# A change to a kernel

A Trainium2 kernel in Tile. Each change is traced through the code before it is run; then its result is given, and at the end why.

## The inputs

From the reference program:

~~~python
D_MODEL = 1024
BATCH = 1
SEQ = 1024
DEPTH = 2
HEAD_DIM = 64
DIFF_HEADS = D_MODEL // (4 * HEAD_DIM)
FOX_HEADS = D_MODEL // (2 * HEAD_DIM)
DIFF_QK = DIFF_HEADS * 2 * HEAD_DIM
DIFF_V = DIFF_HEADS * 2 * HEAD_DIM
FOX_QK = FOX_HEADS * HEAD_DIM
FOX_V = FOX_HEADS * HEAD_DIM
ATTN_IN_SPLIT = (DIFF_QK, DIFF_QK, DIFF_V, FOX_QK, FOX_QK, FOX_V, FOX_HEADS)
ATTN_IN_WIDTH = sum(ATTN_IN_SPLIT)
ATTN_OUT_WIDTH = DIFF_V + FOX_V
Q_BLOCK = 128
FORGET_BIAS_INIT = 3.0
RNN_BLOCK_W = 128
RNN_WIDTH = (4 * D_MODEL // 3) // RNN_BLOCK_W * RNN_BLOCK_W
RNN_BLOCKS = RNN_WIDTH // RNN_BLOCK_W
CONV_WIDTH = 4
RG_C = 8.0
D_FF = 4 * D_MODEL
PLE_DIM = 256
N_ATTN_LAYERS = (DEPTH + 1) // 2
N_REC_LAYERS = DEPTH // 2
NORM_EPS = 1e-6
SUBLN_EPS = 1e-5
kernel_name = "hybrid_diff_fox_rglru_block"
~~~

The reference program's inputs, by name, type and shape:

~~~text
x: float32 [1, 1024, 1024]
p: float32 [2, 1, 1024, 256]
ln_mix_pre: float32 [2, 1024]
ln_mix_post: float32 [2, 1024]
ln_mlp_pre: float32 [2, 1024]
ln_mlp_post: float32 [2, 1024]
mlp_w_up: float32 [2, 1024, 4096]
mlp_w_down: float32 [2, 4096, 1024]
ple_w_proj: float32 [2, 256, 1024]
ple_norm: float32 [2, 1024]
ple_w_gate: float32 [2, 1024, 1024]
attn_w_in: float32 [1, 1024, 3080]
attn_b_forget: float32 [1, 8]
attn_w_out: float32 [1, 1024, 1024]
diff_lambda_q1: float32 [1, 64]
diff_lambda_k1: float32 [1, 64]
diff_lambda_q2: float32 [1, 64]
diff_lambda_k2: float32 [1, 64]
diff_subln: float32 [1, 128]
rec_w_in: float32 [1, 1024, 2560]
rec_conv_w: float32 [1, 4, 1280]
rec_conv_b: float32 [1, 1280]
rec_wx: float32 [1, 10, 128, 128]
rec_bx: float32 [1, 1280]
rec_wa: float32 [1, 10, 128, 128]
rec_ba: float32 [1, 1280]
rec_a_param: float32 [1, 1280]
rec_w_out: float32 [1, 1280, 1024]
~~~

## The kernel

This version passes the check below.

~~~python
import math
from contextlib import ExitStack
import concourse.bass as bass
import concourse.tile as tile
from concourse import bass_utils, mybir
from concourse.masks import make_identity
from concourse._compat import with_exitstack
F32 = mybir.dt.float32
F32R = mybir.dt.float32r
BF16 = mybir.dt.bfloat16
AF = mybir.ActivationFunctionType
ALU = mybir.AluOpType
PSUM = bass.MemoryType.PSUM
DRAM = bass.MemoryType.DRAM
P = 128
S = 1024
D = 1024
NT = S // P
KB = D // P
HD = 64
DH = 4
FH = 8
PD = 256
FF = 4096
RW = 1280
RB = RW // P
EPS = 1e-6
SUB_EPS = 1e-5
LAM_INIT = 0.8 - 0.6 * math.exp(-0.3 * 0)
NEG = -1.0e30
BIG = 3.0e38
WE = 1056
@with_exitstack
def tile_hybrid_trunk(
    ctx: ExitStack,
    tc: tile.TileContext,
    x, p, ln_mix_pre, ln_mix_post, ln_mlp_pre, ln_mlp_post, mlp_w_up, mlp_w_down,
    ple_w_proj, ple_norm, ple_w_gate, attn_w_in, attn_b_forget, attn_w_out,
    diff_lambda_q1, diff_lambda_k1, diff_lambda_q2, diff_lambda_k2, diff_subln,
    rec_w_in, rec_conv_w, rec_conv_b, rec_wx, rec_bx, rec_wa, rec_ba,
    rec_a_param, rec_w_out,
    out,
    stop_after=None,
):
    nc = tc.nc
    def f32(ap):
        return ap.bitcast(F32)
    const = ctx.enter_context(tc.tile_pool(name="const", bufs=1))
    dram = ctx.enter_context(tc.tile_pool(name="dram", bufs=1, space=DRAM))
    upool = ctx.enter_context(tc.tile_pool(name="upool", bufs=1))
    wpool = ctx.enter_context(tc.tile_pool(name="wpool", bufs=3))
    ps = ctx.enter_context(tc.tile_pool(name="ps", bufs=2, space=PSUM))
    ident = const.tile([P, P], F32, name="ident")
    make_identity(nc, ident)
    nhalf = const.tile([P, 1], F32, name="nhalf")
    nc.vector.memset(nhalf, -0.5)
    onesm = const.tile([P, P], F32, name="onesm")
    nc.vector.memset(onesm, 1.0 / P)
    one1 = const.tile([P, 1], F32, name="one1")
    nc.vector.memset(one1, 1.0)
    u_h = [upool.tile([P, KB, 512], F32R, name=f"uh{t}") for t in range(2)]
    u_l = [upool.tile([P, KB, 512], F32R, name=f"ul{t}") for t in range(2)]
    hD = [dram.tile([P, D], F32, name=f"hD{t}") for t in range(NT)]
    eD = [[dram.tile([P, D], F32, name=f"eD{l}_{t}") for t in range(NT)] for l in range(2)]
    def mm_bank(i=0):
        return ps.tile([P, 512], F32, name="mm" if i % 2 == 0 else "tp")
    def split(dst_h, dst_l, src):
        nc.scalar.copy(out=dst_h, in_=src)
        nc.vector.tensor_tensor(out=dst_l, in0=src, in1=f32(dst_h), op=ALU.subtract)
    class W:
        pass
    wslots = [(wpool, "wA", 3)] * 3
    wcount = [0]
    def stage(src, a, n):
        raw = wpool.tile([P, WE], F32, name="wraw", bufs=2)
        pool, tag, nb = wslots[wcount[0] % len(wslots)]
        wcount[0] += 1
        wh = pool.tile([P, WE], F32R, name=tag + "h", bufs=nb)
        wl = pool.tile([P, WE], F32R, name=tag + "l", bufs=nb)
        tot = a * n
        nc.sync.dma_start(out=raw[:, :tot].rearrange("p (a n) -> p a n", n=n), in_=src)
        split(wh[:, :tot], wl[:, :tot], raw[:, :tot])
        w = W()
        w.h = wh[:, :tot].rearrange("p (a n) -> p a n", n=n)
        w.l = wl[:, :tot].rearrange("p (a n) -> p a n", n=n)
        return w
    def stage_k(wap, k0, nk, c0, ncol):
        src = wap[k0 * P:(k0 + nk) * P, c0:c0 + ncol].rearrange("(k q) c -> q k c", q=P)
        return stage(src, nk, ncol)
    def stage_row(wap, r0):
        return stage_k(wap, r0, 1, 0, D)
    def mm3(dst, lh, ll, rh, rl, start, stop):
        nc.tensor.matmul(dst, lh, rh, start=start, stop=False)
        nc.tensor.matmul(dst, lh, rl, start=False, stop=False)
        nc.tensor.matmul(dst, ll, rh, start=False, stop=stop)
    def feat_group(dst, w, th):
        for kb in range(KB):
            mm3(dst, w.h[:, kb, :], w.l[:, kb, :], u_h[th][:, kb, :], u_l[th][:, kb, :],
                kb == 0, kb == KB - 1)
    def tok_group(dst, tb, pick, nkb=KB, lhs=None):
        th, j = divmod(tb, 4)
        sl = slice(j * P, (j + 1) * P)
        for kb in range(nkb):
            if kb < KB:
                lh, ll = u_h[th][:, kb, sl], u_l[th][:, kb, sl]
            else:
                lh, ll = lhs(kb, th, sl)
            rh, rl = pick(kb)
            mm3(dst, lh, ll, rh, rl, kb == 0, kb == nkb - 1)
    def rms(small, junk, src, n=D, eps=EPS):
        ss = small.tile([P, 1], F32, name="ss", bufs=4)
        nc.scalar.activation(out=junk, in_=src, func=AF.Square, accum_out=ss)
        ms = small.tile([P, 1], F32, name="ms", bufs=4)
        nc.gpsimd.tensor_scalar(out=ms, in0=ss, scalar1=1.0 / n, scalar2=eps,
                                op0=ALU.mult, op1=ALU.add)
        rs = small.tile([P, 1], F32, name="rs", bufs=4)
        nc.gpsimd.tensor_tensor(out=rs, in0=ms, in1=nhalf, op=ALU.pow)
        return rs
    def scale_gain(dst, src, rs, g):
        nc.vector.scalar_tensor_tensor(out=dst, in0=src, scalar=rs, in1=g,
                                       op0=ALU.mult, op1=ALU.mult)
    def to_u(tb, n):
        th, j = divmod(tb, 4)
        for hf in range(2):
            tp = ps.tile([P, 512], F32, name="tp")
            for q in range(4):
                kb = hf * 4 + q
                nc.tensor.transpose(tp[:, q * P:(q + 1) * P], n[:, kb * P:(kb + 1) * P], ident)
            dh = u_h[th][:, hf * 4:(hf + 1) * 4, j * P:(j + 1) * P]
            dl = u_l[th][:, hf * 4:(hf + 1) * 4, j * P:(j + 1) * P]
            split(dh, dl, tp.rearrange("p (k t) -> p k t", t=P))
    pend = []
    def to_u_later(tb, n):
        pend.append((tb, n))
    def need_u(tbs):
        todo = [q for q in pend if q[0] in tbs]
        pend[:] = [q for q in pend if q[0] not in tbs]
        for tb, n in todo:
            to_u(tb, n)
    def bcast_row(dst, row):
        nc.sync.dma_start(out=dst, in_=row.broadcast_to(list(dst.shape)))
    def log_sigmoid(dst, z, work, nm):
        shp = list(z.shape)
        def t(n):
            return work.tile(shp, F32, name=f"{nm}_{n}")
        az, e, d, t1, t2, acc = t("az"), t("e"), t("d"), t("t1"), t("t2"), t("acc")
        nc.vector.scalar_tensor_tensor(out=az, in0=z, scalar=-1.0, in1=z, op0=ALU.mult, op1=ALU.max)
        nc.scalar.activation(out=e, in_=az, func=AF.Exp, scale=-1.0)
        nc.vector.tensor_scalar(out=d, in0=e, scalar1=2.0, scalar2=None, op0=ALU.add)
        nc.vector.reciprocal(out=d, in_=d)
        nc.vector.tensor_tensor(out=t1, in0=e, in1=d, op=ALU.mult)
        nc.vector.tensor_tensor(out=t2, in0=t1, in1=t1, op=ALU.mult)
        nc.vector.memset(acc, 1.0 / 17.0)
        for k in range(15, 0, -2):
            nc.vector.tensor_tensor(out=acc, in0=acc, in1=t2, op=ALU.mult)
            nc.vector.tensor_scalar(out=acc, in0=acc, scalar1=1.0 / k, scalar2=None, op0=ALU.add)
        nc.vector.tensor_tensor(out=acc, in0=acc, in1=t1, op=ALU.mult)
        nc.vector.tensor_scalar(out=d, in0=z, scalar1=0.0, scalar2=None, op0=ALU.min)
        nc.vector.scalar_tensor_tensor(out=dst, in0=acc, scalar=-2.0, in1=d, op0=ALU.mult, op1=ALU.add)
    cols = const.tile([P, 81], F32, name="cols")
    lsp = const.tile([P, RB], F32, name="lsp")
    nlsp = const.tile([P, RB], F32, name="nlsp")
    bfg = const.tile([P, FH], F32, name="bfg")
    neglam = const.tile([P, 1], F32, name="neglam")
    CW, CB, BX, BA, AP_, SUB = 0, 40, 50, 60, 70, 80
    def setup_small(work):
        rows = work.tile([81, P], F32, name="rows")
        nc.sync.dma_start(out=rows[0:40, :], in_=rec_conv_w[0].rearrange("j (n q) -> (j n) q", q=P))
        for off, ap in ((CB, rec_conv_b), (BX, rec_bx), (BA, rec_ba), (AP_, rec_a_param)):
            nc.sync.dma_start(out=rows[off:off + RB, :], in_=ap[0].rearrange("(n q) -> n q", q=P))
        nc.sync.dma_start(out=rows[80:81, :], in_=diff_subln)
        tp = ps.tile([P, 512], F32, name="tp")
        nc.tensor.transpose(tp[:, 0:81], rows, ident[0:81, 0:81])
        nc.scalar.copy(out=cols, in_=tp[:, 0:81])
        log_sigmoid(lsp, cols[:, AP_:AP_ + RB], work, "la")
        nc.vector.tensor_scalar(out=lsp, in0=lsp, scalar1=8.0, scalar2=None, op0=ALU.mult)
        nc.vector.tensor_scalar(out=nlsp, in0=lsp, scalar1=-1.0, scalar2=None, op0=ALU.mult)
        nc.vector.tensor_scalar(out=cols[:, SUB:SUB + 1], in0=cols[:, SUB:SUB + 1],
                                scalar1=1.0 - LAM_INIT, scalar2=None, op0=ALU.mult)
        bcast_row(bfg, attn_b_forget)
        lv = work.tile([P, 4, HD], F32, name="lv")
        for i, ap in enumerate((diff_lambda_q1, diff_lambda_k1, diff_lambda_q2, diff_lambda_k2)):
            bcast_row(lv[:, i, :], ap)
        ls = work.tile([P, 2], F32, name="ls")
        pr = work.tile([P, HD], F32, name="pr")
        for i in range(2):
            nc.vector.tensor_tensor_reduce(out=pr, in0=lv[:, 2 * i, :], in1=lv[:, 2 * i + 1, :],
                                           scale=1.0, scalar=0.0, op0=ALU.mult, op1=ALU.add,
                                           accum_out=ls[:, i:i + 1])
        nc.scalar.activation(out=ls, in_=ls, func=AF.Exp)
        nc.vector.tensor_tensor(out=neglam, in0=ls[:, 1:2], in1=ls[:, 0:1], op=ALU.subtract)
        nc.vector.tensor_scalar(out=neglam, in0=neglam, scalar1=-LAM_INIT, scalar2=None, op0=ALU.add)
    def ple_setup(layer, work, pt_tag=("pt", 2), ph_tag="pth_", pl_tag="ptl_", hl_bufs=2, e_tag=("erow", 2)):
        wt, g_ = [], []
        def one(tb):
            if not wt:
                raw = wpool.tile([P, WE], F32, name="wraw", bufs=2)
                g_.append(raw[:, 0:D])
                bcast_row(g_[0], ple_norm[layer:layer + 1, :])
                wt.extend(stage_row(ple_w_proj[layer], r) for r in range(2))
            pt = work.tile([P, PD], F32, name=pt_tag[0], bufs=pt_tag[1])
            nc.sync.dma_start(out=pt, in_=p[layer, 0, tb * P:(tb + 1) * P, :])
            tp = ps.tile([P, 512], F32, name="tp")
            for q in range(2):
                nc.tensor.transpose(tp[:, q * P:(q + 1) * P], pt[:, q * P:(q + 1) * P], ident)
            ph = work.tile([P, PD], F32R, name=ph_tag, bufs=hl_bufs)
            pl = work.tile([P, PD], F32R, name=pl_tag, bufs=hl_bufs)
            split(ph, pl, tp[:, 0:PD])
            acc = ps.tile([P, D], F32, name="sc")
            for nh in range(2):
                cs = slice(nh * 512, (nh + 1) * 512)
                for k in range(2):
                    ks = slice(k * P, (k + 1) * P)
                    mm3(acc[:, cs], ph[:, ks], pl[:, ks], wt[k].h[:, 0, cs], wt[k].l[:, 0, cs],
                        k == 0, k == 1)
            e = work.tile([P, D], F32, name=e_tag[0], bufs=e_tag[1])
            rs = rms(work, e, acc)
            scale_gain(e, acc, rs, g_[0])
            nc.sync.dma_start(out=eD[layer][tb], in_=e)
        return one
    def mixer_attention():
        qD = [dram.tile([P, S], F32, name=f"qD{b}") for b in range(8)]
        kD = [dram.tile([P, S], F32, name=f"kD{b}") for b in range(8)]
        vD = [dram.tile([S, 256], F32, name=f"vD{b}") for b in range(4)]
        oD = [dram.tile([P, S], F32, name=f"oD{b}") for b in range(8)]
        offs = [P * (q * (q + 1)) // 2 for q in range(NT + 1)]
        frD = dram.tile([FH, offs[NT]], F32, name="frD")
        w_in = attn_w_in[0]
        with ExitStack() as cx:
            at = cx.enter_context(tc.tile_pool(name="at", bufs=1))
            zt = at.tile([P, NT, FH], F32, name="zt")
            def feat_tile(c0, dst, scale):
                ws = []
                def group(th):
                    if not ws:
                        ws.append(stage_k(w_in, 0, KB, c0, P))
                    acc = mm_bank()
                    need_u(range(th * 4, th * 4 + 4))
                    feat_group(acc, ws[0], th)
                    st = at.tile([P, 512], F32, name="st", bufs=2)
                    nc.scalar.mul(out=st, in_=acc, mul=scale)
                    nc.sync.dma_start(out=dst[:, th * 512:(th + 1) * 512], in_=st)
                return [lambda th=th: group(th) for th in range(2)]
            def tok_chunk(c0, dst, extra=0):
                n = 256 + extra
                ws = []
                def group(tb):
                    if not ws:
                        ws.extend(stage_k(w_in, 4 * i, 4, c0, n) for i in range(2))
                    acc = mm_bank()
                    need_u([tb])
                    tok_group(acc[:, 0:n], tb,
                              lambda kb: (ws[kb // 4].h[:, kb % 4, :], ws[kb // 4].l[:, kb % 4, :]))
                    st = at.tile([P, 512], F32, name="st", bufs=2)
                    nc.scalar.copy(out=st[:, 0:256], in_=acc[:, 0:256])
                    nc.sync.dma_start(out=dst[tb * P:(tb + 1) * P, :], in_=st[:, 0:256])
                    if extra:
                        nc.vector.tensor_tensor(out=zt[:, tb, :], in0=acc[:, 256:n], in1=bfg, op=ALU.add)
                return [lambda tb=tb: group(tb) for tb in range(NT)]
            def load_dup(src, m):
                d = at.tile([P, S], F32, name="dup", bufs=3)
                for hf in range(2):
                    nc.sync.dma_start(out=d[hf * HD:(hf + 1) * HD, :], in_=src[m * HD:(m + 1) * HD, :])
                return d
            def load_map(blk, m):
                kd = load_dup(kD[blk], m)
                kh = at.tile([P, S], F32R, name="kh", bufs=3)
                kl = at.tile([P, S], F32R, name="kl", bufs=3)
                nc.scalar.copy(out=kh, in_=kd)
                nc.gpsimd.tensor_tensor(out=kl, in0=kd, in1=f32(kh), op=ALU.subtract)
                qd = load_dup(qD[blk], m)
                qs = at.tile([P, S], F32R, name="qs", bufs=3)
                nc.scalar.copy(out=qs, in_=qd)
                nc.gpsimd.tensor_tensor(out=qs[HD:P, :], in0=qd[HD:P, :], in1=f32(qs[HD:P, :]),
                                        op=ALU.subtract)
                return kh, kl, qs
            def load_v(c, c0):
                vr = at.tile([P, NT, P], F32, name="dup", bufs=3)
                nc.sync.dma_start(out=vr, in_=vD[c].rearrange("(k q) e -> q k e", q=P)[:, :, c0:c0 + P])
                return vr
            def softmax(mp, qb, bias):
                kh, kl, qs = mp
                w = (qb + 1) * P
                sps = ps.tile([P, D], F32, name="sc")
                ql = qs[:, qb * P:(qb + 1) * P]
                for c0 in range(0, w, 512):
                    c1 = min(w, c0 + 512)
                    nc.tensor.matmul(sps[:, c0:c1], ql, kh[:, c0:c1], start=True, stop=False)
                    nc.tensor.matmul(sps[:, c0:c1], ql, kl[:, c0:c1], start=False, stop=True)
                sn = at.tile([P, S], F32, name="sn", bufs=5)
                nm = at.tile([P, 1], F32, name="nm", bufs=6)
                nc.vector.tensor_tensor_reduce(out=sn[:, :w], in0=sps[:, :w], in1=bias, scale=-1.0,
                                               scalar=BIG, op0=ALU.add, op1=ALU.min, accum_out=nm)
                z = at.tile([P, 1], F32, name="z", bufs=6)
                nc.scalar.activation(out=sn[:, :w], in_=sn[:, :w], func=AF.Exp, scale=-1.0,
                                     bias=nm, accum_out=z)
                r = at.tile([P, 1], F32, name="r", bufs=6)
                nc.vector.reciprocal(out=r, in_=z)
                return sn, r
            def attend(g, prob, av, terms):
                def turn(i):
                    tp = ps.tile([P, 512], F32, name="tp")
                    n = 512 if i < g else 384
                    blocks = [(2 * i, 0, 0), (2 * i, 1, 1), (2 * i + 1, 0, 2), (2 * i + 1, 1, 3)]
                    if i == g:
                        blocks = [(2 * i, 0, 0), (2 * i, 1, 1), (2 * i + 1, 1, 2)]
                    for kb, j, pos in blocks:
                        nc.tensor.transpose(tp[:, pos * P:(pos + 1) * P],
                                            prob[j][:, kb * P:(kb + 1) * P], ident)
                    th = at.tile([P, 512], F32R, name="pth", bufs=3)
                    tl = at.tile([P, 512], F32R, name="ptl", bufs=3)
                    split(th[:, :n], tl[:, :n], tp[:, :n])
                    return th, tl
                def product(i, pt):
                    for kk in range(2):
                        kb = 2 * i + kk
                        full = not (i == g and kk == 1)
                        rc = slice(kk * 256, kk * 256 + (256 if full else P))
                        oc = slice(0, 256) if full else slice(P, 256)
                        for t, (lh, which) in enumerate(terms):
                            nc.tensor.matmul(av[:, oc], lh[:, kb, :], pt[which][:, rc],
                                             start=(kb == 0 and t == 0),
                                             stop=(kb == 2 * g + 1 and t == len(terms) - 1))
                prev = turn(0)
                for i in range(1, g + 1):
                    cur = turn(i)
                    product(i - 1, prev)
                    prev = cur
                product(g, prev)
            class Diff:
                def __init__(self, h):
                    self.h = h
                def load(self):
                    h = self.h
                    self.bias = at.tile([P, S], F32, name="bias", bufs=2)
                    slope = 2.0 ** (-8.0 * (h + 1) / DH)
                    nc.gpsimd.iota(self.bias, pattern=[[1, S]], base=-(S - P), channel_multiplier=-1,
                                   allow_small_or_imprecise_dtypes=True)
                    nc.vector.tensor_scalar(out=self.bias, in0=self.bias, scalar1=slope, scalar2=None,
                                            op0=ALU.mult)
                    nc.gpsimd.affine_select(out=self.bias, in_=self.bias, pattern=[[-1, S]],
                                            compare_op=ALU.is_ge, fill=NEG, base=S - P,
                                            channel_multiplier=1)
                    self.mp = [load_map(h, m) for m in range(2)]
                    vr = load_v(h // 2, (h % 2) * P)
                    self.vh = at.tile([P, NT, P], F32R, name="vh")
                    self.vl = at.tile([P, NT, P], F32R, name="vl")
                    split(self.vh, self.vl, vr)
                def scores(self, g):
                    prob = []
                    for j in range(2):
                        qb = 2 * g + j
                        w = (qb + 1) * P
                        b = self.bias[:, S - w:S]
                        p0, r0 = softmax(self.mp[0], qb, b)
                        p1, r1 = softmax(self.mp[1], qb, b)
                        c1 = at.tile([P, 1], F32, name="c1", bufs=4)
                        nc.vector.tensor_tensor(out=c1, in0=r1, in1=neglam, op=ALU.mult)
                        nc.scalar.mul(out=p0[:, :w], in_=p0[:, :w], mul=r0)
                        nc.vector.scalar_tensor_tensor(out=p0[:, :w], in0=p1[:, :w], scalar=c1,
                                                       in1=p0[:, :w], op0=ALU.mult, op1=ALU.add)
                        prob.append(p0)
                    return prob
                def values(self, g, prob):
                    h = self.h
                    av = mm_bank()[:, 0:256]
                    attend(g, prob, av, [(self.vh, 0), (self.vh, 1), (self.vl, 0)])
                    o = at.tile([P, 256], F32, name="ot", bufs=2)
                    nc.scalar.copy(out=o, in_=av)
                    def norm():
                        tq = ps.tile([P, 512], F32, name="tp")
                        for j in range(2):
                            nc.tensor.transpose(tq[:, j * P:(j + 1) * P], o[:, j * P:(j + 1) * P], ident)
                        oq = at.tile([P, 256], F32, name="oq", bufs=2)
                        for j in range(2):
                            js = slice(j * P, (j + 1) * P)
                            rs = rms(at, oq[:, js], tq[:, js], n=P, eps=SUB_EPS)
                            nc.vector.tensor_scalar(out=oq[:, js], in0=tq[:, js], scalar1=rs, scalar2=None,
                                                    op0=ALU.mult)
                        def back():
                            tb_ = ps.tile([P, 512], F32, name="tp")
                            for j in range(2):
                                nc.tensor.transpose(tb_[:, j * P:(j + 1) * P], oq[:, j * P:(j + 1) * P], ident)
                            of = at.tile([P, 256], F32, name="of", bufs=2)
                            nc.scalar.mul(out=of, in_=tb_[:, 0:256], mul=cols[:, SUB:SUB + 1])
                            nc.sync.dma_start(out=oD[h][:, g * 256:(g + 1) * 256], in_=of)
                        later.append(back)
                    later.append(norm)
            class Fox:
                def __init__(self, h, direct):
                    self.h, self.direct = h, direct
                def load(self):
                    pr, s = divmod(self.h, 2)
                    self.pr, self.s = pr, s
                    self.mn, self.lw = ((slice(0, HD), slice(HD, P)) if s == 0 else
                                        (slice(HD, P), slice(0, HD)))
                    self.mp = load_map(4 + pr, s)
                    vr = load_v(2 + pr // 2, (pr % 2) * P)
                    self.vs = at.tile([P, NT, P], F32R, name="vh" if s == 0 else "vl")
                    split(self.vs[:, :, self.mn], self.vs[:, :, self.lw], vr[:, :, s * HD:(s + 1) * HD])
                def scores(self, g):
                    prob = []
                    for j in range(2):
                        qb = 2 * g + j
                        w = (qb + 1) * P
                        b = at.tile([P, S], F32, name="bias", bufs=2)
                        nc.sync.dma_start(out=b[:, :w],
                                          in_=frD[self.h:self.h + 1, offs[qb]:offs[qb] + w].broadcast_to([P, w]))
                        nc.gpsimd.affine_select(out=b[:, w - P:w], in_=b[:, w - P:w], pattern=[[-1, P]],
                                                compare_op=ALU.is_ge, fill=NEG, base=0,
                                                channel_multiplier=1)
                        pq, r = softmax(self.mp, qb, b[:, :w])
                        nc.vector.tensor_scalar(out=pq[:, :w], in0=pq[:, :w], scalar1=r, scalar2=None,
                                                op0=ALU.mult)
                        prob.append(pq)
                    return prob
                def values(self, g, prob):
                    mn, lw = self.mn, self.lw
                    av = mm_bank()[:, 0:256]
                    attend(g, prob, av, [(self.vs, 0), (self.vs, 1)])
                    tmp = at.tile([P, 256], F32, name="ot", bufs=2)
                    nc.scalar.copy(out=tmp[mn, :], in_=av[lw, :])
                    o = at.tile([P, 256], F32, name="of", bufs=2)
                    nc.vector.tensor_tensor(out=o[mn, :], in0=av[mn, :], in1=tmp[mn, :], op=ALU.add)
                    if self.direct:
                        th, cc = divmod(g, 2)
                        cs = slice(cc * 256, (cc + 1) * 256)
                        split(u_h[th][mn, 4 + self.pr, cs], u_l[th][mn, 4 + self.pr, cs], o[mn, :])
                    else:
                        nc.sync.dma_start(out=oD[4 + self.pr][mn, g * 256:(g + 1) * 256], in_=o[mn, :])
            def forget_bias():
                lf = at.tile([P, NT, FH], F32, name="lf")
                log_sigmoid(lf, zt, at, "lf")
                fr = at.tile([P, S], F32, name="dup", bufs=3)
                tp = ps.tile([P, D], F32, name="sc")
                for tb in range(NT):
                    nc.tensor.transpose(tp[0:FH, tb * P:(tb + 1) * P], lf[:, tb, :], ident)
                nc.scalar.copy(out=fr[0:FH, :], in_=tp[0:FH, :])
                cum = at.tile([P, S], F32, name="dup", bufs=3)
                nc.vector.tensor_tensor_scan(out=cum[0:FH, :], data0=one1[0:FH, :].to_broadcast([FH, S]),
                                             data1=fr[0:FH, :], initial=0.0, op0=ALU.mult, op1=ALU.add)
                for qb in range(NT):
                    w = (qb + 1) * P
                    rel = at.tile([P, S], F32, name="sn", bufs=5)
                    nc.vector.tensor_scalar(out=rel[0:FH, :w], in0=cum[0:FH, :w], scalar1=-1.0,
                                            scalar2=cum[0:FH, qb * P:qb * P + 1], op0=ALU.mult, op1=ALU.add)
                    nc.sync.dma_start(out=frD[:, offs[qb]:offs[qb] + w], in_=rel[0:FH, :w])
            def reload():
                for b in (0, 1, 2, 3, 6, 7, 4):
                    t = at.tile([P, S], F32, name="dup", bufs=3)
                    nc.sync.dma_start(out=t, in_=oD[b])
                    for th in range(2):
                        cs = slice(th * 512, (th + 1) * 512)
                        split(u_h[th][:, b, :], u_l[th][:, b, :], t[:, cs])
            def feats(blk):
                c = blk * P if blk < 4 else 1536 + (blk - 4) * P
                return feat_tile(c, qD[blk], HD ** -0.5), feat_tile(c + 512, kD[blk], 1.0)
            order = [0, 1, 2, 3, 6, 7, 4, 5]
            heads = {b: [Diff(b)] if b < 4 else [Fox(2 * (b - 4) + s, b == 5) for s in range(2)]
                     for b in order}
            vchunk = {0: (1024, 0, 0), 2: (1280, 1, 0), 6: (2816, 3, FH), 4: (2560, 2, 0)}
            def block_work(blk):
                q, k = feats(blk)
                w = q + k
                if blk in vchunk:
                    c0, i, ex = vchunk[blk]
                    v = tok_chunk(c0, vD[i], extra=ex)
                    w = (v + [forget_bias] + w) if ex else (w + v)
                return w
            q, k = feats(0)
            c0, i, ex = vchunk[0]
            for f in [q[0], k[0], q[1], k[1]] + tok_chunk(c0, vD[i]):
                f()
            ple = ple_setup(0, at, ("st", 2), "pth", "ptl", 3, ("dup", 3))
            work_of = {b: block_work(order[n + 1]) if n + 1 < len(order) else
                       [lambda tb=tb: ple(tb) for tb in range(NT)] for n, b in enumerate(order)}
            units = [(b, hd, g) for b in order for hd in heads[b] for g in range(4)]
            left = {b: len([1 for u in units if u[0] == b]) for b in order}
            later = []
            loaded = set()
            def ensure(hd):
                if id(hd) not in loaded:
                    loaded.add(id(hd))
                    hd.load()
            ensure(units[0][1])
            probs = {0: units[0][1].scores(0)}
            for i, (blk, hd, g) in enumerate(units):
                work = work_of[blk]
                def fill(frac):
                    k = math.ceil(len(work) / max(1, left[blk] - 1) * frac)
                    for _ in range(min(k, len(work))):
                        work.pop(0)()
                if left[blk] == 1:
                    fill(1e9)
                if i + 1 < len(units):
                    _, nhd, ng = units[i + 1]
                    ensure(nhd)
                    probs[i + 1] = nhd.scores(ng)
                fill(0.5)
                run, later[:] = later[:], []
                for f in run:
                    f()
                hd.values(g, probs.pop(i))
                fill(1.0)
                left[blk] -= 1
                if blk == 5 and left[blk] == 7:
                    reload()
    def mixer_recurrent(hyD):
        w_in = rec_w_in[0]
        HALO = 3
        with ExitStack() as cx:
            rp = cx.enter_context(tc.tile_pool(name="rp", bufs=1))
            g1 = ple_setup(1, rp)
            def col(off, n):
                return cols[:, off + n:off + n + 1]
            for c in range(RB // 2):
                blks = (2 * c, 2 * c + 1)
                ys, xcs, xhs, gxs, gas, a_s = {}, {}, {}, {}, {}, {}
                wxr = {n: stage_k(w_in, 0, KB, RW + n * P, P) for n in blks}
                xrs = {n: rp.tile([P, HALO + S], F32, name="xr", bufs=2) for n in blks}
                order = [(n, th) for th in range(2) for n in blks] if c == 0 else \
                        [(n, th) for n in blks for th in range(2)]
                for n, th in order:
                    if th == 0:
                        nc.vector.memset(xrs[n][:, 0:HALO], 0.0)
                    need_u(range(th * 4, th * 4 + 4))
                    acc = mm_bank(th)
                    feat_group(acc, wxr[n], th)
                    nc.scalar.copy(out=xrs[n][:, HALO + th * 512:HALO + (th + 1) * 512], in_=acc)
                for n in blks:
                    xr = xrs[n]
                    xc = rp.tile([P, S], F32, name="xc", bufs=2)
                    nc.scalar.activation(out=xc, in_=xr[:, HALO:HALO + S], func=AF.Identity,
                                         scale=col(CW + 3 * RB, n), bias=col(CB, n))
                    for j in range(3):
                        nc.vector.scalar_tensor_tensor(out=xc, in0=xr[:, j:j + S], scalar=col(CW + j * RB, n),
                                                       in1=xc, op0=ALU.mult, op1=ALU.add)
                    xcs[n] = xc
                    xh = rp.tile([P, S], F32R, name="xh", bufs=2)
                    xl = rp.tile([P, S], F32R, name="xl", bufs=2)
                    split(xh, xl, xc)
                    xhs[n] = (xh, xl)
                for n in blks:
                    w = stage_k(w_in, 0, KB, n * P, P)
                    y = rp.tile([P, S], F32, name="y", bufs=3)
                    for th in range(2):
                        acc = mm_bank(th)
                        feat_group(acc, w, th)
                        nc.scalar.activation(out=y[:, th * 512:(th + 1) * 512], in_=acc,
                                             func=AF.Gelu_apprx_tanh)
                    ys[n] = y
                    wg = wpool.tile([P, WE], F32, name="wraw", bufs=2)
                    nc.sync.dma_start(out=wg[:, 0:P], in_=rec_wx[0, n])
                    nc.sync.dma_start(out=wg[:, P:2 * P], in_=rec_wa[0, n])
                    wgh = rp.tile([P, 2 * P], F32R, name="wgh", bufs=2)
                    wgl = rp.tile([P, 2 * P], F32R, name="wgl", bufs=2)
                    split(wgh, wgl, wg[:, 0:2 * P])
                    gx = rp.tile([P, S], F32, name="gx", bufs=3)
                    ga = rp.tile([P, S], F32, name="ga", bufs=2)
                    xh, xl = xhs[n]
                    for i, (dst, boff) in enumerate(((gx, BX), (ga, BA))):
                        acc = ps.tile([P, D], F32, name="sc")
                        ks = slice(i * P, (i + 1) * P)
                        for th in range(2):
                            cs = slice(th * 512, (th + 1) * 512)
                            mm3(acc[:, cs], wgh[:, ks], wgl[:, ks], xh[:, cs], xl[:, cs], True, True)
                        nc.scalar.activation(out=dst, in_=acc, func=AF.Sigmoid, bias=col(boff, n))
                    gxs[n], gas[n] = gx, ga
                for n in blks:
                    a = rp.tile([P, S], F32, name="a", bufs=2)
                    nc.scalar.activation(out=a, in_=gas[n], func=AF.Exp, scale=lsp[:, n:n + 1])
                    nc.scalar.activation(out=gas[n], in_=gas[n], func=AF.Tanh, scale=nlsp[:, n:n + 1])
                    a_s[n] = a
                    m2 = rp.tile([P, S], F32, name="m2", bufs=1)
                    nc.scalar.activation(out=m2, in_=a, func=AF.Square)
                    nc.vector.scalar_tensor_tensor(out=gas[n], in0=m2, scalar=1.0, in1=gas[n],
                                                   op0=ALU.add, op1=ALU.mult)
                    nc.vector.tensor_tensor(out=gxs[n], in0=gxs[n], in1=xcs[n], op=ALU.mult)
                for n in blks:
                    nc.scalar.activation(out=gas[n], in_=gas[n], func=AF.Sqrt)
                    nc.vector.memset(gas[n][:, 0:1], 1.0)
                    nc.vector.tensor_tensor(out=gxs[n], in0=gxs[n], in1=gas[n], op=ALU.mult)
                    hs = rp.tile([P, S], F32, name="hs", bufs=2)
                    nc.vector.tensor_tensor_scan(out=hs, data0=a_s[n], data1=gxs[n], initial=0.0,
                                                 op0=ALU.mult, op1=ALU.add)
                    nc.vector.tensor_tensor(out=hs, in0=hs, in1=ys[n], op=ALU.mult)
                    nc.sync.dma_start(out=hyD[n], in_=hs)
            for tb in range(NT):
                g1(tb)
    class Main:
        def __init__(self, mp):
            self.mp = mp
            self.acc = [mp.tile([P, D], F32, name=f"acc{t}") for t in range(NT)]
            wslots.extend([(mp, "wB", 2)] * 2)
        def gain(self, row):
            g = self.mp.tile([P, D], F32, name="gain", bufs=2)
            bcast_row(g, row)
            return g
        def hrow(self, src=None):
            t = self.mp.tile([P, D], F32, name="hrow", bufs=4)
            if src is not None:
                nc.sync.dma_start(out=t, in_=src)
            return t
        def post(self, tb, g, src):
            h = self.hrow(src)
            junk = self.mp.tile([P, 512], F32, name="r", bufs=2).bitcast(BF16)
            a = self.acc[tb]
            rs = rms(self.mp, junk, a)
            scale_gain(a, a, rs, g)
            nc.vector.tensor_tensor(out=h, in0=h, in1=a, op=ALU.add)
            return h
        def pre(self, tb, g, h):
            a = self.acc[tb]
            rs = rms(self.mp, a, h)
            scale_gain(a, h, rs, g)
            to_u_later(tb, a)
        def tok_product(self, wap, nkb, evac, lhs=None):
            for nh in range(2):
                w = [stage_k(wap, 2 * i, 2, nh * 512, 512) for i in range(nkb // 2)]
                for tb in range(NT):
                    acc = mm_bank(tb)
                    if nh == 0:
                        need_u([tb])
                    tok_group(acc, tb, lambda kb: (w[kb // 2].h[:, kb % 2, :], w[kb // 2].l[:, kb % 2, :]),
                              nkb, lhs)
                    if nh == 1:
                        need_u(range(0, tb - 1))
                    evac(tb, nh, acc)
        def mlp(self, layer, done):
            NSC = FF // 512
            for c in range(NSC):
                hid, ws = {}, {}
                order = [(fb, th) for fb in range(4) for th in range(2)]
                if c == 0:
                    order = [(0, 0), (1, 0), (0, 1), (1, 1)] + order[4:]
                for fb, th in order:
                    if fb not in ws:
                        ws[fb] = stage_k(mlp_w_up[layer], 0, KB, c * 512 + fb * P, P)
                    if c == 0:
                        need_u(range(th * 4, th * 4 + 4))
                    acc = mm_bank(th)
                    feat_group(acc, ws[fb], th)
                    r = self.mp.tile([P, 512], F32, name="r", bufs=2)
                    hh = self.mp.tile([P, 512], F32R, name="hh", bufs=8)
                    hl = self.mp.tile([P, 512], F32R, name="hl", bufs=8)
                    nc.scalar.activation(out=r, in_=acc, func=AF.Relu)
                    nc.scalar.activation(out=hh, in_=r, func=AF.Square)
                    nc.vector.tensor_tensor(out=acc, in0=r, in1=r, op=ALU.mult)
                    nc.vector.tensor_tensor(out=hl, in0=acc, in1=f32(hh), op=ALU.subtract)
                    hid[fb, th] = (hh, hl)
                wd = [stage_row(mlp_w_down[layer], c * 4 + k) for k in range(4)]
                for tb in range(NT):
                    th, j = divmod(tb, 4)
                    sl = slice(j * P, (j + 1) * P)
                    acc = ps.tile([P, D], F32, name="sc")
                    for nh in range(2):
                        cs = slice(nh * 512, (nh + 1) * 512)
                        for k in range(4):
                            hh, hl = hid[k, th]
                            mm3(acc[:, cs], hh[:, sl], hl[:, sl], wd[k].h[:, 0, cs], wd[k].l[:, 0, cs],
                                k == 0, k == 3)
                    if c == 0:
                        nc.vector.tensor_copy(out=self.acc[tb], in_=acc)
                    else:
                        nc.vector.tensor_tensor(out=self.acc[tb], in0=acc, in1=self.acc[tb], op=ALU.add)
                    if c == NSC - 1:
                        need_u(range(0, tb - 1))
                        done(tb)
        def mlp_and_ple(self, layer, last):
            g1 = self.gain(ln_mlp_post[layer:layer + 1, :])
            def after_mlp(tb):
                h = self.post(tb, g1, hD[tb])
                nc.sync.dma_start(out=hD[tb], in_=h)
                to_u_later(tb, h)
            self.mlp(layer, after_mlp)
            g2 = None if last else self.gain(ln_mix_pre[layer + 1:layer + 2, :])
            def gate(tb, nh, acc):
                cs = slice(nh * 512, (nh + 1) * 512)
                a = self.acc[tb]
                e = self.mp.tile([P, 512], F32, name="hh", bufs=8)
                h = self.mp.tile([P, 512], F32, name="hl", bufs=8)
                nc.sync.dma_start(out=e, in_=eD[layer][tb][:, cs])
                nc.sync.dma_start(out=h, in_=hD[tb][:, cs])
                sg = self.mp.tile([P, 512], F32, name="r", bufs=2)
                nc.scalar.activation(out=sg, in_=acc, func=AF.Sigmoid)
                nc.vector.tensor_tensor(out=e, in0=e, in1=sg, op=ALU.mult)
                nc.vector.tensor_tensor(out=a[:, cs], in0=h, in1=e, op=ALU.add)
                if last:
                    nc.sync.dma_start(out=out[0, tb * P:(tb + 1) * P, cs], in_=a[:, cs])
                elif nh == 1:
                    nc.sync.dma_start(out=hD[tb], in_=a)
                    n = self.hrow()
                    rs = rms(self.mp, n, a)
                    scale_gain(n, a, rs, g2)
                    to_u_later(tb, n)
            self.tok_product(ple_w_gate[layer], KB, gate)
        def mix_out(self, layer, wap, nkb, src, lhs=None):
            g1 = self.gain(ln_mix_post[layer:layer + 1, :])
            g2 = self.gain(ln_mlp_pre[layer:layer + 1, :])
            def after(tb, nh, acc):
                nc.scalar.copy(out=self.acc[tb][:, nh * 512:(nh + 1) * 512], in_=acc)
                if nh == 1:
                    h = self.post(tb, g1, src(tb))
                    nc.sync.dma_start(out=hD[tb], in_=h)
                    self.pre(tb, g2, h)
            self.tok_product(wap, nkb, after, lhs=lhs)
    with tc.tile_pool(name="start", bufs=1) as sp:
        g = sp.tile([P, D], F32, name="g0")
        xts = [sp.tile([P, D], F32, name=f"xt{t}") for t in range(NT)]
        for tb in range(NT):
            nc.sync.dma_start(out=xts[tb], in_=x[0, tb * P:(tb + 1) * P, :])
            if tb == 0:
                bcast_row(g, ln_mix_pre[0:1, :])
        for tb in range(NT):
            n = sp.tile([P, D], F32, name="xn", bufs=3)
            rs = rms(sp, n, xts[tb])
            scale_gain(n, xts[tb], rs, g)
            to_u(tb, n)
        setup_small(sp)
    mixer_attention()
    with tc.tile_pool(name="main0", bufs=1) as mp:
        m = Main(mp)
        m.mix_out(0, attn_w_out[0], KB, lambda tb: x[0, tb * P:(tb + 1) * P, :])
        m.mlp_and_ple(0, False)
        del wslots[3:]
    hyD = [dram.tile([P, S], F32, name=f"hyD{n}") for n in range(RB)]
    mixer_recurrent(hyD)
    with tc.tile_pool(name="main1", bufs=1) as mp:
        m = Main(mp)
        extra = {}
        for n in range(RB):
            t = m.hrow(hyD[n])
            for th in range(2):
                cs = slice(th * 512, (th + 1) * 512)
                if n < KB:
                    split(u_h[th][:, n, :], u_l[th][:, n, :], t[:, cs])
                else:
                    hh = mp.tile([P, 512], F32R, name="hh", bufs=8)
                    hl = mp.tile([P, 512], F32R, name="hl", bufs=8)
                    split(hh, hl, t[:, cs])
                    extra[n, th] = (hh, hl)
        m.mix_out(1, rec_w_out[0], RB, lambda tb: hD[tb],
                  lhs=lambda kb, th, sl: (extra[kb, th][0][:, sl], extra[kb, th][1][:, sl]))
        m.mlp_and_ple(1, True)
_INS = ['x', 'p', 'ln_mix_pre', 'ln_mix_post', 'ln_mlp_pre', 'ln_mlp_post', 'mlp_w_up', 'mlp_w_down',
        'ple_w_proj', 'ple_norm', 'ple_w_gate', 'attn_w_in', 'attn_b_forget', 'attn_w_out',
        'diff_lambda_q1', 'diff_lambda_k1', 'diff_lambda_q2', 'diff_lambda_k2', 'diff_subln',
        'rec_w_in', 'rec_conv_w', 'rec_conv_b', 'rec_wx', 'rec_bx', 'rec_wa', 'rec_ba',
        'rec_a_param', 'rec_w_out']
_OUTS = [((1, 1024, 1024), 'float32')]
def kernel(**inputs):
    import numpy as _np
    import concourse.bacc as _bacc
    import concourse.tile as _tile
    from concourse import mybir as _mybir
    from concourse.bass_utils import run_bass_kernel_spmd as _run
    nc = _bacc.Bacc("TRN2", target_bir_lowering=False, num_devices=1)
    arrays, args = {}, []
    for name in _INS:
        a = _np.ascontiguousarray(inputs[name])
        arrays[f"in_{name}_dram"] = a
        args.append(nc.dram_tensor(f"in_{name}_dram", a.shape, _mybir.dt.from_np(a.dtype), kind="ExternalInput").ap())
    for i, (shape, dtype) in enumerate(_OUTS):
        dt = _mybir.dt.from_np(_np.dtype(dtype))
        args.append(nc.dram_tensor(f"out_{i}_dram", shape, dt, kind="ExternalOutput").ap())
    with _tile.TileContext(nc) as tc:
        tile_hybrid_trunk(tc, *args)
    r = _run(nc, [arrays], core_ids=[0])
    got = tuple(r.results[0][f"out_{i}_dram"] for i in range(len(_OUTS)))
    return got[0]
~~~

## The check

Each version is built for the chip and then run in the instruction-level simulator with its race detector on. The run must end, and the outputs must be finite and agree with the reference within bounds. A version can fail by a data race, a semaphore race, a deadlock, NaN or inf, wrong values, a read of memory that it has not written, or a refusal by the build. The simulator fills memory that was never written with NaN and refuses most reads of bytes that still belong to an earlier tile. Tile gives a tile its slot at its first write; tiles of one tag take their slots in the order in which the code first writes them, while other ready work may be reordered; a deadlock over slots is found when the kernel is built.

## Change 1, to the kernel above

~~~diff
--- before.py
+++ after.py
@@ -328,8 +328,8 @@
                     prev = cur
                 product(g, prev)
             class Diff:
-                def __init__(self, h):
-                    self.h = h
+                def __init__(self, h, direct):
+                    self.h, self.direct = h, direct
                 def load(self):
                     h = self.h
                     self.bias = at.tile([P, S], F32, name="bias", bufs=2)
@@ -381,14 +381,23 @@
                             tb_ = ps.tile([P, 512], F32, name="tp")
                             for j in range(2):
                                 nc.tensor.transpose(tb_[:, j * P:(j + 1) * P], oq[:, j * P:(j + 1) * P], ident)
-                            of = at.tile([P, 256], F32, name="of", bufs=2)
-                            nc.scalar.mul(out=of, in_=tb_[:, 0:256], mul=cols[:, SUB:SUB + 1])
-                            nc.sync.dma_start(out=oD[h][:, g * 256:(g + 1) * 256], in_=of)
+                            sub = cols[:, SUB:SUB + 1]
+                            if self.direct:
+                                th, cc = divmod(g, 2)
+                                cs = slice(cc * 256, (cc + 1) * 256)
+                                dh, dl = u_h[th][:, h, cs], u_l[th][:, h, cs]
+                                nc.scalar.mul(out=dh, in_=tb_[:, 0:256], mul=sub)
+                                nc.vector.scalar_tensor_tensor(out=dl, in0=tb_[:, 0:256], scalar=sub, in1=f32(dh),
+                                                               op0=ALU.mult, op1=ALU.subtract)
+                            else:
+                                of = at.tile([P, 256], F32, name="of", bufs=2)
+                                nc.scalar.mul(out=of, in_=tb_[:, 0:256], mul=sub)
+                                nc.sync.dma_start(out=oD[h][:, g * 256:(g + 1) * 256], in_=of)
                         later.append(back)
                     later.append(norm)
             class Fox:
-                def __init__(self, h, direct):
-                    self.h, self.direct = h, direct
+                def __init__(self, h):
+                    self.h = h
                 def load(self):
                     pr, s = divmod(self.h, 2)
                     self.pr, self.s = pr, s
@@ -422,12 +431,7 @@
                     nc.scalar.copy(out=tmp[mn, :], in_=av[lw, :])
                     o = at.tile([P, 256], F32, name="of", bufs=2)
                     nc.vector.tensor_tensor(out=o[mn, :], in0=av[mn, :], in1=tmp[mn, :], op=ALU.add)
-                    if self.direct:
-                        th, cc = divmod(g, 2)
-                        cs = slice(cc * 256, (cc + 1) * 256)
-                        split(u_h[th][mn, 4 + self.pr, cs], u_l[th][mn, 4 + self.pr, cs], o[mn, :])
-                    else:
-                        nc.sync.dma_start(out=oD[4 + self.pr][mn, g * 256:(g + 1) * 256], in_=o[mn, :])
+                    nc.sync.dma_start(out=oD[4 + self.pr][mn, g * 256:(g + 1) * 256], in_=o[mn, :])
             def forget_bias():
                 lf = at.tile([P, NT, FH], F32, name="lf")
                 log_sigmoid(lf, zt, at, "lf")
@@ -446,7 +450,7 @@
                                             scalar2=cum[0:FH, qb * P:qb * P + 1], op0=ALU.mult, op1=ALU.add)
                     nc.sync.dma_start(out=frD[:, offs[qb]:offs[qb] + w], in_=rel[0:FH, :w])
             def reload():
-                for b in (0, 1, 2, 3, 6, 7, 4):
+                for b in (4, 5, 6, 7, 0, 1, 2):
                     t = at.tile([P, S], F32, name="dup", bufs=3)
                     nc.sync.dma_start(out=t, in_=oD[b])
                     for th in range(2):
@@ -455,21 +459,21 @@
             def feats(blk):
                 c = blk * P if blk < 4 else 1536 + (blk - 4) * P
                 return feat_tile(c, qD[blk], HD ** -0.5), feat_tile(c + 512, kD[blk], 1.0)
-            order = [0, 1, 2, 3, 6, 7, 4, 5]
-            heads = {b: [Diff(b)] if b < 4 else [Fox(2 * (b - 4) + s, b == 5) for s in range(2)]
+            order = [6, 7, 4, 5, 0, 1, 2, 3]
+            heads = {b: [Diff(b, b == 3)] if b < 4 else [Fox(2 * (b - 4) + s) for s in range(2)]
                      for b in order}
-            vchunk = {0: (1024, 0, 0), 2: (1280, 1, 0), 6: (2816, 3, FH), 4: (2560, 2, 0)}
+            vchunk = {6: (2816, 3, FH), 4: (2560, 2, 0), 0: (1024, 0, 0), 2: (1280, 1, 0)}
             def block_work(blk):
                 q, k = feats(blk)
                 w = q + k
                 if blk in vchunk:
                     c0, i, ex = vchunk[blk]
-                    v = tok_chunk(c0, vD[i], extra=ex)
-                    w = (v + [forget_bias] + w) if ex else (w + v)
+                    w = w + tok_chunk(c0, vD[i], extra=ex)
                 return w
-            q, k = feats(0)
-            c0, i, ex = vchunk[0]
-            for f in [q[0], k[0], q[1], k[1]] + tok_chunk(c0, vD[i]):
+            q, k = feats(6)
+            c0, i, ex = vchunk[6]
+            v = tok_chunk(c0, vD[i], extra=ex)
+            for f in v[0:4] + [q[0], k[0]] + v[4:8] + [forget_bias, q[1], k[1]]:
                 f()
             ple = ple_setup(0, at, ("st", 2), "pth", "ptl", 3, ("dup", 3))
             work_of = {b: block_work(order[n + 1]) if n + 1 < len(order) else
@@ -503,8 +507,12 @@
                 hd.values(g, probs.pop(i))
                 fill(1.0)
                 left[blk] -= 1
-                if blk == 5 and left[blk] == 7:
+                if blk == 3 and left[blk] == 3:
                     reload()
+            for _ in range(2):
+                run, later[:] = later[:], []
+                for f in run:
+                    f()
     def mixer_recurrent(hyD):
         w_in = rec_w_in[0]
         HALO = 3
@@ -763,7 +771,7 @@
     for i, (shape, dtype) in enumerate(_OUTS):
         dt = _mybir.dt.from_np(_np.dtype(dtype))
         args.append(nc.dram_tensor(f"out_{i}_dram", shape, dt, kind="ExternalOutput").ap())
-    with _tile.TileContext(nc) as tc:
+    with _tile.TileContext(nc, schedule_with_timeline_sim=True) as tc:
         tile_hybrid_trunk(tc, *args)
     r = _run(nc, [arrays], core_ids=[0])
     got = tuple(r.results[0][f"out_{i}_dram"] for i in range(len(_OUTS)))
~~~

### Trace

**Step 1. The diff, hunk by hunk.**
- `Diff.__init__` gains `direct`.
- `back` gains a direct branch: it writes `u_h[th][:, h, cs]` and `u_l`, reading PSUM `tb_` (tag `tp`) and `cols`; the other branch keeps tag `of` and `oD[h]`.
- `Fox` loses `direct`; its output always goes to `oD[4 + self.pr]`.
- `reload` now reads oD blocks (4, 5, 6, 7, 0, 1, 2) through tag `dup`.
- `order` is now [6, 7, 4, 5, 0, 1, 2, 3], with block 3 direct.
- `block_work` no longer places `forget_bias`.
- The prologue runs `v[0:4] + [q[0], k[0]] + v[4:8] + [forget_bias, q[1], k[1]]`. This touches, among others, tags `wAh`, `wAl`, `wraw`, `mm`, `st`, `sn`, `dup`.
- `reload()` fires at `blk == 3 and left[blk] == 3`.
- Two final drains of `later` are added.
- `TileContext` gets `schedule_with_timeline_sim=True`.

**Step 2. The direct branch of `back`.** For h = 3, g = 0..3: `divmod(g, 2)` gives th 0,0,1,1 and cc 0,1,0,1, so the column slices are 0:256 and 256:512 of each half. ScalarE reads PSUM and writes SBUF F32R. VectorE computes `tb_*sub - f32(dh)`, with one PSUM tensor input, one SBUF tensor input and a [P,1] scalar; the Trainium skill's PSUM page limits VectorE to one PSUM tensor input, and there is exactly one. Shapes are [128,256] throughout. `sub` is written in `setup_small`, before the mixer. The operands close as legal.

**Step 3. Fox output.** `o[mn, :]` goes to rows `mn` of `oD[4 + pr]`, for s = 0 and s = 1, with g covering 4*256 = 1024 columns. All of oD[4..7] is written over eight units per block. Their units precede block 0 in `order`, so those reads in `reload` follow their writes.

**Step 4. Prologue columns.** `vchunk[6]` is (2816, 3, 8): n = 264, columns 2816:3080, and the input width is 6*512 + 8 = 3080. `stage_k(w_in, 4*i, 4, c0, 264)` uses 4*264 = 1056 = `WE`. All eight `v` groups write `zt` before `forget_bias` reads it, and `bfg` comes from `setup_small`. Values close here.

**Step 5. Prologue weight slots.** During attention `wslots = [(wpool, "wA", 3)] * 3`, since `wslots.extend` happens only in `Main`. So every `stage` takes one of three slots of `wAh` and one of three of `wAl`. The stagings by hand:
- v[0]: `ws.extend(stage_k(...) for i in range(2))` makes V0 and V1, slots 0 and 1.
- v[1], v[2], v[3]: nothing new; they read V0 and V1.
- q[0]: stages Q, slot 2.
- k[0]: stages K, the fourth tile, which needs a slot from V0, V1 or Q.

Who still reads those? `tok_group` picks `ws[kb // 4]` for kb 0..7, so v[4] to v[7] read both V0 and V1; their releases come after the matmuls of v[7]. Q is read again by q[1], the next-to-last entry of the list. None of the three can be released before groups that the code places after k[0].

**Step 6. Can the later groups run ahead of k[0]?** Only if they need nothing ordered behind it. k[0] does `acc = mm_bank()`, tag `mm`, and so do v[4] to v[7]. Tiles of one tag are first written in code order, so the `mm` tile of v[4] gets its slot after k[0]'s. The first write of k[0]'s `acc` is `nc.tensor.matmul(dst, lh, rh, ...)` with `lh = w.h` of K, which needs K's slot. The cycle is: K waits for V0 (or V1 or Q); V0 waits for v[7]'s matmuls; v[7]'s `acc` waits behind k[0]'s `acc`; that waits for K. Having two `mm` buffers does not help, as the order of first writes blocks, not a lack of banks. The `st` tag gives the same order a second time.

**Step 7. Compared with the earlier prologue.** It ran q[0], k[0], q[1], k[1], holding only Q and K, and then staged V0 and V1. The fourth tile took Q's slot, whose last reader q[1] came earlier in code. There the wait points backwards; in the new list it points forwards. Elsewhere in attention, `block_work` finishes q, then k, then v, with at most two tiles open. So the prologue is the only place in attention with four weight tiles open at once.

**Step 8. `reload` timing.** Block 3 has four units, so `left[3]` is 3 after its g = 0 unit. The queue `later` is followed:
- Unit (2, 3) ends with [back(2,2), norm(2,3)].
- Unit (3, 0) runs both, and norm(2,3) appends back(2,3). Then `hd.values` appends norm(3,0).
- `reload()` fires with [back(2,3), norm(3,0)] still queued.

back(2,3) is what writes `oD[2][:, 768:1024]`. `reload` reads all of `oD[2]` first in code, so 256 columns have no writer before the read. That would be a read of unwritten DRAM, a second fault at run time.

**Step 9. Remaining places.** At the loop's end `later` holds [back(3,2), norm(3,3)]. The first drain runs both and appends back(3,3); the second runs that. The u_h block 3 writes therefore complete in code. The last `tok_chunk` and feature reads of `u_h` are issued in blocks before 3, in whose work only `ple` remains, and it does not read u. `reload` overwriting u is thus a plain write-after-read dependency. What `schedule_with_timeline_sim` does is not in the printed lines, and the verdict does not rest on it.

**Step 10. Weighing.** Two faults stand. The early `reload` would show only when the simulator runs. The slot cycle in the prologue involves three `wA` slots, four open tiles and the ordered `mm` tag, and holds on any schedule that keeps the first-write order of a tag. It is met while the kernel is scheduled, so the build is expected to stop with a deadlock before the `oD[2]` read can happen.

Verdict before the run: it deadlocks (chance of passing: 2 in 100).

### Result

The version deadlocked.

~~~text
DeadlockException: Deadlock detected!
Tile wAh_565 (needed by I-568, InstTensorCopy from kernel.py::68) is waiting for a slot of tag 'wAh' (without tag= or offset=, a tile's tag is its name) of pool 'wpool' (bufs=3); all of that tag's slots are held by wAh_403, wAh_409, wAh_531.
Tile wraw_1038 (needed by I-1041, InstDMACopy from kernel.py::81) is waiting for a slot of tag 'wraw' (without tag= or offset=, a tile's tag is its name) of pool 'wpool' (bufs=2); all of that tag's slots are held by wraw_564, wraw_922.
If the tiles on a line above must be live at the same time, raise bufs= for their tag or give some of them another tag.
  line 774, in kernel: with _tile.TileContext(nc, schedule_with_timeline_sim=True) as tc:
~~~

## Trying a fix

Steps 5 and 6 found this: `wAh_565` is K, and `wAh_403`, `wAh_409` and `wAh_531` are V0, V1 and Q. The `wraw` line follows, since `wraw_564` feeds K. Finishing `v` before `q[0]` lets V0's slot free. Step 8's early `reload` is mended too.

~~~diff
--- before.py
+++ after.py
@@ -474,5 +474,5 @@
             c0, i, ex = vchunk[6]
             v = tok_chunk(c0, vD[i], extra=ex)
-            for f in v[0:4] + [q[0], k[0]] + v[4:8] + [forget_bias, q[1], k[1]]:
+            for f in v + [forget_bias, q[0], k[0], q[1], k[1]]:
                 f()
             ple = ple_setup(0, at, ("st", 2), "pth", "ptl", 3, ("dup", 3))
@@ -508,5 +508,5 @@
                 fill(1.0)
                 left[blk] -= 1
-                if blk == 3 and left[blk] == 3:
+                if blk == 3 and left[blk] == 2:
                     reload()
             for _ in range(2):
~~~

K now waits for a value tile whose last reader, `v[7]`, precedes it in code. With `left[3] == 2`, unit (3, 1) has run back(2,3), so all of `oD[2]` is written before `reload`. No tile or byte is added. The Fox to Diff change reuses `vl` as Diff to Diff did, without a cycle. The remaining risk is the altered scheduling under `schedule_with_timeline_sim`; it is small against two recounted cures. Chance of passing: 88 in 100.

The patched version passed the check.

The pass shows that the two hunks together suffice; the patched version was not run on a chip. The patch cures the slot cycle for the check. The moved `reload` call was not tested alone, so the run does not prove that hunk by itself. What is given up is the interleaving: `q[0]` and `k[0]` no longer stand between `v[3]` and `v[4]`. Raising `bufs` for `wAh` and `wAl` to 4 would also break the cycle, but it was not tried, and the space is doubtful. It adds two tiles of 4224 bytes, 8.25 KiB per partition. By the printed tile sizes, the pools open during attention already take about 207 KiB per partition, and the Trainium skill's SBUF page gives about 208 KiB as usable.

## Why change 1 failed

The deciding rule is that the tiles of one tag are first written in the order of the code, which the check's description gives; that the scheduler may reorder other ready work does not loosen it. Before the change, each weight tile that took a used slot waited only for readers placed earlier in the code. For the second fault, `reload` has to stand after the last write of each block that it reads.

On a chip. The build stops while the instructions are being ordered, so no program exists and nothing reaches a chip.

The trace in hindsight. Step 6 decided it, on step 5's count of open tiles over three slots, and both hold. Step 8's second fault was never run, because the build stopped first; the patched version no longer contains it, since unit (3, 1) has run back(2,3) by the time `left[blk] == 2`. Step 9 left open what `schedule_with_timeline_sim=True` does. The patched version keeps that argument and passes, so it does not by itself make this kernel fail.

To carry over. When work groups that stage their weights on first use are interleaved in a new order, count the staged tiles whose last reader still lies ahead and compare with the tag's `bufs`. When one more is staged, check that some slot's readers all come earlier in the code, or that those which come later do not wait for the new tile, directly or through the order of a tag's first writes.
